# A change to a kernel

A Trainium2 kernel in raw Bass for eight cores. Each change is traced through the code before it is run; then its result is given, and at the end why.

## The inputs

From the reference program:

~~~python
D_MODEL = 1024
BATCH = 8
SEQ = 4096
DEPTH = 2
N_EVEN = (DEPTH + 1) // 2
N_ODD = DEPTH // 2
RMS_EPS = 1e-5
LN_EPS = 1e-5
D_FF = 4 * D_MODEL
GM_WIDTH = D_MODEL
GM_GROUPS = 8
GM_CH = GM_WIDTH // GM_GROUPS
GM_CHUNK = 128
SSM_D_INNER = D_MODEL
SSM_HEADDIM = 64
SSM_HEADS = SSM_D_INNER // SSM_HEADDIM
SSM_GROUPS = 4
SSM_STATE = 128
SSM_CONV = 4
SSD_CHUNK = 128
SSM_CONV_DIM = SSM_D_INNER + 2 * SSM_GROUPS * SSM_STATE
IN_EVEN = 2 * GM_WIDTH + SSM_D_INNER + SSM_CONV_DIM + SSM_HEADS
MIX_EVEN = GM_WIDTH + SSM_D_INNER
ATTN_HEADS = 16
ATTN_KV_HEADS = 2
ATTN_HEAD_DIM = 64
ATTN_WINDOW = 128
ATTN_BLOCK = ATTN_WINDOW
QKV_DIM = (ATTN_HEADS + 2 * ATTN_KV_HEADS) * ATTN_HEAD_DIM
kernel_name = "hybrid_gmlp_ssd_swa_sinks"
def setup_inputs(seed: int = 0) -> dict:
    key = jax.random.key(seed)
    ks = jax.random.split(key, 24)
    nrm = jax.random.normal
    f32 = jnp.float32
    dt0 = jnp.exp(jax.random.uniform(ks[10], (N_EVEN, SSM_HEADS), f32, np.log(1e-3), np.log(1e-1)))
    return {
        "x": nrm(ks[0], (BATCH, SEQ, D_MODEL), f32),
        "norm_mix_g": 1.0 + 0.02 * nrm(ks[1], (DEPTH, D_MODEL), f32),
        "norm_mlp_g": 1.0 + 0.02 * nrm(ks[2], (DEPTH, D_MODEL), f32),
        "final_norm_g": 1.0 + 0.02 * nrm(ks[3], (D_MODEL,), f32),
        "w_in_even": nrm(ks[4], (N_EVEN, D_MODEL, IN_EVEN), f32) * D_MODEL ** -0.5,
        "w_out_even": nrm(ks[5], (N_EVEN, MIX_EVEN, D_MODEL), f32) * MIX_EVEN ** -0.5,
        "gm_ln_g": 1.0 + 0.02 * nrm(ks[6], (N_EVEN, GM_WIDTH), f32),
        "gm_ln_b": 0.02 * nrm(ks[7], (N_EVEN, GM_WIDTH), f32),
        "gm_w_s": nrm(ks[8], (N_EVEN, GM_GROUPS, GM_CHUNK, GM_CHUNK), f32) * 0.5 * GM_CHUNK ** -0.5,
        "gm_b_s": 1.0 + 0.02 * nrm(ks[9], (N_EVEN, GM_GROUPS, GM_CHUNK), f32),
        "ssm_conv_w": nrm(ks[11], (N_EVEN, SSM_CONV, SSM_CONV_DIM), f32) * SSM_CONV ** -0.5,
        "ssm_conv_b": 0.02 * nrm(ks[12], (N_EVEN, SSM_CONV_DIM), f32),
        "ssm_dt_bias": dt0 + jnp.log(-jnp.expm1(-dt0)),
        "ssm_a_log": jnp.log(jax.random.uniform(ks[13], (N_EVEN, SSM_HEADS), f32, 1.0, 16.0)),
        "ssm_d": 1.0 + 0.1 * nrm(ks[14], (N_EVEN, SSM_HEADS), f32),
        "ssm_norm_g": 1.0 + 0.02 * nrm(ks[15], (N_EVEN, SSM_D_INNER), f32),
        "w_qkv": nrm(ks[16], (N_ODD, D_MODEL, QKV_DIM), f32) * D_MODEL ** -0.5,
        "b_qkv": 0.02 * nrm(ks[17], (N_ODD, QKV_DIM), f32),
        "w_o": nrm(ks[18], (N_ODD, ATTN_HEADS * ATTN_HEAD_DIM, D_MODEL), f32) * (ATTN_HEADS * ATTN_HEAD_DIM) ** -0.5,
        "b_o": 0.02 * nrm(ks[19], (N_ODD, D_MODEL), f32),
        "attn_sinks": 0.5 * nrm(ks[20], (N_ODD, ATTN_HEADS), f32),
        "w_up": nrm(ks[21], (DEPTH, D_MODEL, D_FF), f32) * D_MODEL ** -0.5,
        "w_down": nrm(ks[22], (DEPTH, D_FF, D_MODEL), f32) * D_FF ** -0.5,
    }
~~~

## The kernel

This version passes the check below. Parts that the changes do not touch are left out, as marked.

~~~python
import numpy as np
from contextlib import ExitStack
import concourse.bass as bass
import concourse.mybir as mybir
from concourse.bass_utils import run_bass_kernel_spmd
F32 = mybir.dt.float32
BF16 = mybir.dt.bfloat16
AF = mybir.ActivationFunctionType
ALU = mybir.AluOpType
AX = mybir.AxisListType
PP_GMIX0, PP_GMLP0, PP_GMIX1, PP_GMLP1 = 0, 8, 16, 24
PP_CONVW, PP_CONVB, PP_BQ, PP_BK, PP_NG, PP_LNG, PP_LNB = 32, 96, 112, 120, 121, 129, 137
# ... lines 13 to 24 left out
    def at(self, t, k=0):
        return self.sem, (t * self.per + k + 1) * self.unit
    def inc(self, t, k=0):
        assert self.given == t * self.per + k, (self.given, t, k)
        self.given += 1
        return self.sem, self.unit
# ... lines 31 to 50 left out
    for oc in range(16):
# ... lines 52 to 106 left out
        self.NT, self.nb, self.nw, self.twice = NT, nb, nw, twice
# ... lines 108 to 128 left out
def norm_order(NT):
    seq = [("a", 0, c) for c in range(4)]
    for t in range(NT):
        seq += [("b", t, c) for c in range(4)] + [("c", t, c) for c in range(4)]
        if t + 1 < NT:
# ... lines 134 to 143 stand in the diff
        return nc.dram_tensor(name, shape, dt, kind=kind).ap()
    def sb(name, shape, dt):
        return st.enter_context(nc.sbuf_tensor(name, shape, dt))
    def sig(name, per, unit=1):
        return Sig(nc, st, name, per, unit)
# ... lines 149 to 185 left out
    yTm = sb("yTm", [128, 8, 512], BF16)
    yTd = sb("yTd", [128, 8, 512], BF16)
# ... lines 188 to 190 left out
    ys = [sb("ys%d" % i, [128, 1024], BF16) for i in range(2)]
# ... lines 192 to 197 left out
    ident_bf = sb("ident_bf", [128, 128], BF16)
# ... lines 199 to 224 left out
    K = 1024
# ... lines 226 to 242 left out
    xcT = sview(8 * K, [16, 512], BF16)
    wT = [sview(8 * K + i * 4 * K, [16, 128], BF16) for i in range(2)]
    xtok = sview(24 * K, [4, 1024], BF16)
    mixB = sview(24 * K, [4, 8, 128], BF16)
    Btok = sview(32 * K, [4, 512], BF16)
    sz = sview(36 * K, [4, 1024], BF16)
# ... lines 249 to 256 left out
    aoT = sview(8 * K, [4, 8, 128], BF16)
    Pb = [sview(16 * K + i * K, [2, 256], BF16) for i in range(2)]
    PT = [sview(18 * K + i * K, [4, 128], BF16) for i in range(2)]
    attn = [sview(20 * K + i * 2 * K, [1024], BF16) for i in range(2)]
# ... lines 261 to 270 left out
    def bank16(b):
        return pairs[b // 2][:].bitcast(BF16)[:, (b % 2) * 1024:(b % 2 + 1) * 1024]
# ... lines 273 to 302 left out
    g_eps = sig("g_eps", 1)
# ... lines 304 to 317 stand in the diff
    p_sg = sig("p_sg", 16)
# ... lines 319 to 339 stand in the diff
    a_bo = sig("a_bo", 4)
# ... lines 341 to 347 stand in the diff
    v_co = sig("v_co", 5)
# ... lines 349 to 352 left out
    v_dt = sig("v_dt", 8)
# ... lines 354 to 356 left out
    v_wt = sig("v_wt", 16)
# ... lines 358 to 364 stand in the diff
    v_nm = sig("v_nm", 32)
    v_pt = sig("v_pt", 32)
# ... lines 367 to 369 left out
    v_at = sig("v_at", 4)
# ... lines 371 to 388 left out
    def ready_d(t, b):
        if t == 0 and b in SCALE_D:
            return d_scaled.at(SCALE_D.index(b))
        k = slots_d.slot(t, b)
        return d_cast[k].at(slots_d.cast(t, b)) if slots_d.is_cast(t, b) else d_fill[k].at(slots_d.fill(t, b))
    def kept_m(t, b):
# ... lines 395 to 400 stand in the diff
        if b < M_WOUT:
# ... lines 402 to 404 left out
        if b < M_KV:
            return p_mu[0].at(t, mlp_last_unit(b - M_MLP, 0))
        if b == M_KV:
            return p_q.at(t, 1)
# ... lines 409 to 421 left out
    def sync_program(sp):
        sp.dma_start(out=pp[:], in_=pp_d[:, :]).then_inc(*c_in[0].inc(0))
        sp.dma_start(out=bc[:, :, BC_BV:], in_=bc_d[:, BC_BV:].partition_broadcast(128)).then_inc(*c_in[1].inc(0))
        for c in range(4):
            sp.dma_start(out=h[0][:, c, :], in_=x_d[c * 128:(c + 1) * 128, :]).then_inc(*x0_in[c].inc(0))
        sp.dma_start(out=wdt_f, in_=w_in_d[:, 5120:5136].rearrange("(kc p) c -> p kc c", p=128)).then_inc(*c_in[4].inc(0))
        sp.dma_start(out=gmw_ld, in_=gmw_d.rearrange("g t s -> t g s")).then_inc(*c_in[2].inc(0))
        sp.dma_start(out=bs_f.unsqueeze(1), in_=gmb_d.partition_broadcast(128)).then_inc(*c_in[3].inc(0))
        sp.dma_start(out=bc[:, :, 0:BC_BV], in_=bc_d[:, 0:BC_BV].partition_broadcast(128)).then_inc(*c_in[5].inc(0))
# ... lines 431 to 434 left out
        def load_h(t):
# ... lines 436 to 438 left out
            sp.dma_start(out=h[t % 2][:], in_=x_d[t * 512:(t + 1) * 512, :].rearrange("(c p) d -> p c d", p=128)).then_inc(*h_in.inc(t - 1))
        def store_out(t):
            for c in range(4):
                sp.wait_ge(*v_fo.at(t, c))
                sp.dma_start(out=out_d[t * 512 + c * 128:t * 512 + (c + 1) * 128, :], in_=h[t % 2][:, c, :]).then_inc(*o_out[c].inc(t))
        def keep_m(t, b):
            if slots_m.is_kept(t, b):
                sp.wait_ge(*ready_m(t, b))
                k, n = slots_m.slot(t, b), 8 * cols_m[b]
                sp.dma_start(out=wscr_m[b, :, 0:n], in_=ring_m[k][:, 0:n]).then_inc(*m_kept[k].inc(slots_m.keep(t, b)))
        def keep_d(t, b):
            if slots_d.is_kept(t, b):
                sp.wait_ge(*ready_d(t, b))
                k = slots_d.slot(t, b)
                sp.dma_start(out=wscr_d[b], in_=ring_d[k][:]).then_inc(*d_kept[k].inc(slots_d.keep(t, b)))
        def refill_m(t, b):
            nxt = slots_m.after(t, b)
            if nxt and not slots_m.is_cast(*nxt):
                b2 = nxt[1]
                sp.wait_ge(*kept_m(1 if b2 in TWICE_M else 0, b2))
                if slots_m.is_kept(t, b):
                    sp.wait_ge(*kept_m(t, b))
                sp.wait_ge(*used_m(t, b))
                k, n = slots_m.slot(*nxt), 8 * cols_m[b2]
                sp.dma_start(out=ring_m[k][:, 0:n], in_=wscr_m[b2, :, 0:n]).then_inc(*m_fill[k].inc(slots_m.fill(*nxt)))
        def refill_d(t, b):
            nxt = slots_d.after(t, b)
            if nxt and not slots_d.is_cast(*nxt):
                b2 = nxt[1]
                sp.wait_ge(*kept_d(1 if b2 in TWICE_D else 0, b2))
                if slots_d.is_kept(t, b):
                    sp.wait_ge(*kept_d(t, b))
# ... lines 471 to 476 stand in the diff
                keep_d(t, b)
            if u == mlp_last_unit(b, 1):
                refill_d(t, b)
        for t in range(NT):
# ... lines 481 to 486 stand in the diff
                    for u in SIDE[name]:
# ... lines 488 to 503 left out
        for c in range(4):
            sp.wait_ge(*o_out[c].at(NT - 1))
    def pool_program(pool):
# ... lines 507 to 581 left out
        for t in range(NT):
            for name in NAMES:
# ... lines 584 to 591 left out
                elif name[0] == "g":
# ... lines 593 to 596 left out
                elif name[0] == "s":
                    tc, g = int(name[1]) - 1, int(name[2])
                    if g == 0:
# ... lines 600 to 606 stand in the diff
                    if g == 1:
# ... lines 608 to 613 left out
                    if g == 3:
                        pool.wait_ge(*v_pa.at(t, tc))
# ... lines 616 to 619 left out
                elif name == "bd":
# ... lines 621 to 623 left out
                    for c in range(4):
                        pool.wait_ge(*v_ny.at(nidx["c", t, c]))
# ... lines 626 to 641 left out
        final(NT - 1, 3)
# ... lines 643 to 657 stand in the diff
            if L:
# ... lines 659 to 661 left out
                elif t + 1 < NT and u - u % 2 in NEXT_WO:
                    pe.wait_ge(*v_wp.at(t + 1, 2 * NEXT_WO.index(u - u % 2) + u % 2))
                elif u >= 2:
# ... lines 665 to 670 left out
            if u == mlp_first_unit(blk, L):
# ... lines 672 to 678 stand in the diff
                else:
                    if r == 8:
                        pe.wait_ge(*a_hid[L].at(t, 8 * q + k))
                    m = pe.matmul(bk, lhsT=hid[:, k, what[1] * 128:(what[1] + 1) * 128], rhs=w[:, k, :], start=k == 0, stop=k == 7)
            m.then_inc(*p_mu[L].inc(t, u))
# ... lines 684 to 687 left out
        for c in range(4):
            norm_t("a", 0, c, free=v_nyt.at(c - 1) if c else None)
        for t in range(NT):
            for oc in range(16):
                w = view_m(t, M_XBC + oc // 4)
# ... lines 693 to 719 stand in the diff
                w = view_m(t, M_Z + n)
# ... lines 721 to 726 left out
                    pe.wait_ge(*a_z.at(t, i - 4))
# ... lines 728 to 751 stand in the diff
                        pe.transpose(out=bank(6 + g // 4)[:, (g % 4) * 128:(g % 4 + 1) * 128], in_=gmw_ld[:, g, :], identity=ident_f).then_inc(*gm_tr.inc(g))
# ... lines 753 to 758 left out
            for i in range(8):
# ... lines 760 to 763 left out
                for k in range(8):
                    m = pe.matmul(bank(i % 4), lhsT=w[:, k, (i % 4) * 128:(i % 4 + 1) * 128], rhs=yTm[:, k, :], start=k == 0, stop=k == 7)
# ... lines 766 to 772 stand in the diff
                        m = pe.matmul(bank(4)[:, 64 + tc * 16:64 + (tc + 1) * 16], lhsT=triu_f[:, 127:128].to_broadcast([128, 128]), rhs=dtA3[:, tc, 0:16], start=True, stop=True)
# ... lines 774 to 788 left out
            def gates(tc):
                cs = slice(tc * 128, (tc + 1) * 128)
                if tc:
                    pe.wait_ge(*v_wt.at(t, 4 * tc - 1))
                else:
                    pe.wait_ge(*a_v.at(t, 4))
                    pe.wait_ge(*a_xc.at(t, 15))
# ... lines 796 to 798 left out
            def decay(tc, g):
                cs = slice(tc * 128, (tc + 1) * 128)
# ... lines 801 to 804 left out
                pe.matmul(bank(1).rearrange("p (a b) -> p a b", b=128), lhsT=ident_bf[:], rhs=mneg[:].unsqueeze(1).to_broadcast([128, 4, 128]), start=True, stop=False)
                for hh in range(4):
                    m = pe.matmul(bank(1)[:, hh * 128:(hh + 1) * 128], lhsT=sel[:, 4 * g + hh:4 * g + hh + 1].to_broadcast([96, 128]), rhs=aS[:, cs], start=False, stop=hh == 3)
                m.then_inc(*p_sg.inc(t, i))
            def back(tc, g):
                cs = slice(tc * 128, (tc + 1) * 128)
# ... lines 811 to 818 stand in the diff
                        m = pe.matmul(o, lhsT=identD[:, hd, :], rhs=xtok[:, tc, hd * 64:(hd + 1) * 64], start=False, stop=True)
                    m.then_inc(*p_y.inc(t, tc))
                if g == 1:
                    if tc or t:
                        pe.wait_ge(*(g_pb.at(t, tc - 1) if tc else g_pb.at(t - 1, 3)))
                    pe.wait_ge(*(v_pa.at(t, tc - 1) if tc else v_gm.at(t, 7)))
                    for g2 in range(4):
                        m = pe.matmul(pairs[2][:, g2 * 256:(g2 + 1) * 256], lhsT=xcT[:, 12 + g2, cs], rhs=prev_bf[:, g2 * 256:(g2 + 1) * 256], start=True, stop=True)
                    m.then_inc(*p_z.inc(t, tc))
                if g == 2:
                    pe.wait_ge(*v_t.at(t, 3 * tc))
                    pe.wait_ge(*g_xw.at(t, tc))
# ... lines 831 to 842 stand in the diff
                if g % 2 == 0:
# ... lines 844 to 853 left out
            for s in range(1, 5):
                for g in range(4):
                    if s < 4:
                        decay(s, g)
# ... lines 858 to 865 stand in the diff
                    if tc == 0:
# ... lines 867 to 869 left out
                    if i == 0:
                        pe.wait_ge(*v_wt.at(t, 15))
                        pe.wait_ge(*g_gm.at(t, 7))
                    elif i == 2:
# ... lines 874 to 896 stand in the diff
            pt(t, "bd")
            norm_t("c", t, 3)
            w = view_m(t, M_KV)
# ... lines 900 to 906 stand in the diff
            pe.wait_ge(*v_mu[0].at(t, 60))
            for k in range(8):
                m = pe.matmul(bank(0), lhsT=w[:, k, 0:128], rhs=yTm[:, k, :], start=k == 0, stop=k == 7)
            m.then_inc(*p_q.inc(t, 1))
            pt(t, "kv")
            def query(i):
# ... lines 913 to 919 left out
                for k in range(8):
                    m = pe.matmul(bank(6 + i % 2), lhsT=w[:, k, (i % 4) * 128:(i % 4 + 1) * 128], rhs=yTm[:, k, :], start=k == 0, stop=k == 7)
                m.then_inc(*p_q.inc(t, 2 + i))
                pt(t, "q%d" % i)
            def project(tc, n):
                w = view_m(t, M_WO + n)
# ... lines 926 to 932 stand in the diff
                    pe.wait_ge(*(v_wp.at(0, 2 * (tc - 1) + n) if tc else a_q.at(0, 7 + n)))
# ... lines 934 to 945 stand in the diff
                if n < 32:
                    tc, hd, e = heads(n)
                    cs = slice(tc * 128, (tc + 1) * 128)
                    bk = bank(n % 2)
                    if n >= 2:
                        pe.wait_ge(*a_p.at(t, 2 * (n - 2) + 1))
# ... lines 952 to 957 left out
                    for i in range(2):
                        m = pe.matmul(bk[:, i * 256:(i + 1) * 256], lhsT=qT[64 * e:64 * e + 64, hd - 8 * e + i, cs], rhs=kT[64 * e:64 * e + 64, tc * 128:tc * 128 + 256], start=False, stop=i == 1)
                    m.then_inc(*p_sc.inc(t, n))
                if n >= 2:
                    i = n - 2
# ... lines 963 to 969 stand in the diff
                    m.then_inc(*p_pv.inc(t, i))
                if 0 <= n - 1 < 32:
# ... lines 972 to 1006 stand in the diff
        act.wait_ge(*c_in[1].at(0))
        act.activation(out=aneg[:], in_=bcv(BC_ALOG, 16), func=AF.Exp).then_inc(*set_act.inc(0))
        def norm_sq(q, t, c):
            i = nidx[q, t, c]
# ... lines 1011 to 1013 left out
            else:
# ... lines 1015 to 1021 stand in the diff
            if what[0] == "up":
                bk = bank(6 + u % 2 if L else u % 4)
                if L:
                    act.wait_ge(*p_mu[1].at(t, u))
# ... lines 1026 to 1029 left out
                act.activation(out=hid[:, what[1], :], in_=bk, func=AF.Square).then_inc(*a_hid[L].inc(t, 8 * q + what[1]))
# ... lines 1031 to 1051 left out
        for t in range(NT):
            def conv_in(oc):
                act.wait_ge(*p_in.at(t, oc))
                if oc >= 4:
                    act.wait_ge(*a_xc.at(t, oc - 4))
                act.activation(out=acc[oc % 4], in_=bank(oc % 4), func=AF.Identity, bias=ppc(PP_CONVB + oc), scale=ppc(PP_CONVW + 48 + oc)).then_inc(*a_cv.inc(t, oc))
            def conv_out(oc):
                act.wait_ge(*v_cv.at(t, 4 * oc + 3))
                act.activation(out=xcT[:, oc, :], in_=acc[oc % 4], func=AF.Silu).then_inc(*a_xc.inc(t, oc))
            for oc in range(16):
# ... lines 1062 to 1066 left out
                pt(t, "cv%d" % oc)
# ... lines 1068 to 1070 left out
            for i in range(8):
# ... lines 1072 to 1083 stand in the diff
                    if t == 0:
                        act.wait_ge(*gm_r.at(7))
                    act.wait_ge(*v_dt.at(t, 1))
# ... lines 1087 to 1089 left out
                    act.wait_ge(*v_dt.at(t, 6))
# ... lines 1091 to 1107 left out
            def exps(tc, g):
# ... lines 1109 to 1112 left out
                if i >= 2:
                    act.wait_ge(*v_wt.at(t, i - 2))
# ... lines 1115 to 1163 left out
            act.wait_ge(*p_q.at(t, 1))
# ... lines 1165 to 1168 left out
            def query(i):
                act.wait_ge(*p_q.at(t, 2 + i))
# ... lines 1171 to 1174 left out
            for n in range(34):
                held(t)
                if n < 32:
# ... lines 1178 to 1182 left out
                    for i in range(2):
                        act.activation(out=Pb[n % 2][:, i, :], in_=bank(n % 2)[:, i * 256:(i + 1) * 256], func=AF.Exp, bias=sl[:, 1, hd + i:hd + i + 1], scale=0.125, accum_out=sl[:, 2, hd + i:hd + i + 1]).then_inc(*a_p.inc(t, 2 * n + i))
                if n >= 8 and n % 8 == 0:
# ... lines 1186 to 1195 stand in the diff
                    norm_sq("d", t, n // 32)
                pt(t, "at%d" % n)
                if n < 5:
# ... lines 1199 to 1206 stand in the diff
                if i == 2:
# ... lines 1208 to 1215 left out
    def vector_program(dve):
# ... lines 1217 to 1229 left out
        def norm_y(q, t, c):
            i = nidx[q, t, c]
            src = xs[c % 2] if q == "a" and t else h[t % 2][:, c, :]
# ... lines 1233 to 1242 stand in the diff
            v.then_inc(*s)
        def scale_m(b):
            dve.wait_ge(*m_cast[b % NWM].at(b // NWM))
            scale(view_m(0, b), gain_m[b], m_scaled.inc(SCALE_M.index(b)))
        def scale_d(b):
            dve.wait_ge(*d_cast[b % NWD].at(b // NWD))
            scale(view_d(0, b), 24, d_scaled.inc(SCALE_D.index(b)))
# ... lines 1250 to 1252 left out
        def unit(t, u, L):
# ... lines 1254 to 1262 left out
            dve.wait_ge(*p_mu[L].at(t, u))
            if what[0] == "up":
                dve.tensor_scalar(out=bk, in0=bk, scalar1=0.0, scalar2=None, op0=ALU.max).then_inc(*v_mu[L].inc(t, u))
            else:
                if r == 8:
                    dve.wait_ge(*(added(t, 16 * q - 1, L) if q else v_wp.at(t, 7) if L else v_wo.at(t, 7)))
                hv = h[t % 2][:, what[1], what[2] * 512:(what[2] + 1) * 512]
                dve.tensor_tensor(out=hv, in0=bk, in1=hv, op=ALU.add).then_inc(*v_mu[L].inc(t, 8 * q + r - 8 if L else u))
# ... lines 1271 to 1296 left out
        for t in range(NT):
            for oc in range(16):
# ... lines 1299 to 1312 left out
                if oc == 12:
                    dve.wait_ge(*p_dt.at(t))
                    dve.tensor_tensor(out=dts[:, 0, :].rearrange("p (c h) -> p c h", h=16), in0=bank(5)[:, 0:64].rearrange("p (c h) -> p c h", h=16), in1=bcv(BC_DTB, 16).unsqueeze(1).to_broadcast([128, 4, 16]), op=ALU.add).then_inc(*v_dt.inc(t, 0))
# ... lines 1316 to 1323 stand in the diff
                    return pp[:, PP_CONVW + 16 * k:PP_CONVW + 16 * (k + 1)].unsqueeze(2).to_broadcast([128, 16, n])
# ... lines 1325 to 1348 left out
            for i in range(8):
                if i == 0:
                    dve.wait_ge(*a_dt.at(t, 1))
                    dve.scalar_tensor_tensor(out=dts[:, 4, :], in0=dts[:, 0, :], scalar=0.0, in1=dts[:, 3, :], op0=ALU.max, op1=ALU.add).then_inc(*v_dt.inc(t, 2))
                    dve.wait_ge(*v_dt.at(t, 2))
                    for r in range(3):
                        dve.tensor_tensor(out=dtA3[:, :, 32 * r:32 * r + 16], in0=dts[:, 4, :].rearrange("p (c h) -> p c h", h=16), in1=aneg[:].unsqueeze(1).to_broadcast([128, 4, 16]), op=ALU.mult).then_inc(*v_dt.inc(t, 3 + r))
# ... lines 1356 to 1378 left out
            for i in range(8):
# ... lines 1380 to 1386 left out
                elif tc:
                    layernorm(tc - 1)
                pt(t, "v%d" % i)
            layernorm(3)
# ... lines 1391 to 1402 stand in the diff
                    dve.wait_ge(*g_gm.at(t, g - 2))
                dve.scalar_tensor_tensor(out=acc[g % 2].rearrange("p (c t) -> p c t", t=128), in0=bank(4 + g % 2).rearrange("p (c t) -> p c t", t=128), scalar=ppc(PP_LNG + g), in1=gmR[:, g, :].unsqueeze(1).to_broadcast([128, 4, 128]), op0=ALU.mult, op1=ALU.add).then_inc(*v_gm.inc(t, g))
                if g == 0:
                    dve.wait_ge(*a_dt.at(t, 3))
                    dve.tensor_tensor(out=dts[:, 9, :], in0=dts[:, 9, :], in1=dts[:, 4, :], op=ALU.mult).then_inc(*v_dt.inc(t, 7))
# ... lines 1408 to 1410 left out
            for s in range(1, 5):
                tc = s - 1
                y_ = t1[tc % 2]
                for g in range(4):
                    if s < 4:
                        weights(s, g)
                    if g == 1:
                        dve.wait_ge(*p_z.at(t, tc))
                        dve.wait_ge(*a_dt.at(t, 5))
                        if tc >= 2:
                            dve.wait_ge(*a_bo.at(t, tc - 2))
                        dve.tensor_tensor(out=hs(y_), in0=hs(pairs[2][:]), in1=bc16(dts[:, 7, tc * 16:(tc + 1) * 16]), op=ALU.mult).then_inc(*v_t.inc(t, 3 * tc))
                    if g == 2:
                        dve.wait_ge(*v_t.at(t, 3 * tc))
                        dve.wait_ge(*p_y.at(t, tc))
                        dve.tensor_tensor(out=y_, in0=pairs[1][:], in1=y_, op=ALU.add).then_inc(*v_t.inc(t, 3 * tc + 1))
                        dve.wait_ge(*v_t.at(t, 3 * tc + 1))
                        dve.tensor_tensor(out=y_, in0=y_, in1=sz[:, tc, :], op=ALU.mult).then_inc(*v_t.inc(t, 3 * tc + 2))
                    if g == 3:
# ... lines 1430 to 1437 stand in the diff
            for tc in range(4):
                if tc:
                    norm_y("b", t, tc - 1)
                for n in range(2):
# ... lines 1442 to 1451 stand in the diff
            norm_e("b", t, 3)
            for u in range(64):
# ... lines 1454 to 1464 stand in the diff
            pt(t, "bd")
            norm_e("c", t, 3)
            dve.wait_ge(*p_q.at(t, 0))
# ... lines 1468 to 1479 left out
            for n in range(34):
# ... lines 1481 to 1491 left out
                if 0 <= n - 1 < 32:
# ... lines 1493 to 1496 left out
                    dve.tensor_copy(out=PT[i % 2], in_=bank16(2 + i % 2)[:, 0:512].rearrange("p (a b) -> p a b", b=128)).then_inc(*v_pt.inc(t, i))
                if n >= 9 and n % 8 == 1:
# ... lines 1499 to 1503 left out
                    dve.wait_ge(*a_p.at(t, 16 * tc + 15))
                    dve.tensor_tensor(out=sl[:, 5, :], in0=sl[:, 4, :], in1=sl[:, 2, :], op=ALU.add).then_inc(*v_sm.inc(t, tc))
                    dve.wait_ge(*v_sm.at(t, tc))
                    dve.reciprocal(out=sl[:, 5, :], in_=sl[:, 5, :]).then_inc(*v_rc.inc(t, tc))
# ... lines 1508 to 1521 stand in the diff
                if n < 5:
                    pt(t, "q%d" % (n + 3))
            for i in range(5):
# ... lines 1525 to 1527 left out
                if i == 1:
# ... lines 1529 to 1546 stand in the diff
        if NT == 1:
# ... lines 1548 to 1596 left out
~~~

## The check

Each version is built for the chip and then run in the instruction-level simulator with its race detector on. The run must end, and the outputs must be finite and agree with the reference within bounds. A version can fail by a data race, a semaphore race, a deadlock, NaN or inf, wrong values, a read of memory that it has not written, or a refusal by the build. The simulator fills memory that was never written with NaN and refuses most reads of bytes that still belong to an earlier tile.

## Change 1, to the kernel above

~~~diff
--- before.py
+++ after.py
@@ -134,10 +134,14 @@
             seq += [("a", t + 1, c) for c in range(4)]
         seq += [("d", t, c) for c in range(4)]
     return {k: i for i, k in enumerate(seq)}
+def by_dma(q, t, c):
+    return (q == "a" and t > 0) or (q == "b" and c < 3) or (q == "c" and c < 2) or q == "d"
 def build(NT=8):
     nc = bass.Bass("TRN2", target_bir_lowering=False)
     st = ExitStack()
     nidx = norm_order(NT)
+    turned = [[k for k in sorted(nidx, key=nidx.get) if nidx[k] % 2 == i and by_dma(*k)] for i in range(2)]
+    by_pe = [k for k in sorted(nidx, key=nidx.get) if not by_dma(*k)]
     slots_m = Slots(NT, NBM, NWM, TWICE_M)
     slots_d = Slots(NT, NBD, NWD, TWICE_D)
     def dram(name, shape, dt, kind):
@@ -304,14 +308,15 @@
     v_ny = sig("v_ny", 1)
     p_nt = sig("p_nt", 1)
     v_nyt = sig("v_nyt", 1)
+    y_tr = [sig("y_tr%d" % i, 1, 16) for i in range(2)]
+    x_tr = sig("x_tr", 12, 16)
+    b_tr = [sig("b_tr%d" % i, 1, 16) for i in range(4)]
     p_mu = [sig("p_mu%d" % i, 64) for i in range(2)]
     v_mu = [sig("v_mu0", 64), sig("v_mu1", 32)]
     a_hid = [sig("a_hid%d" % i, 32) for i in range(2)]
     a_rl = sig("a_rl", 32)
     p_in = sig("p_in", 40)
     p_dt = sig("p_dt", 1)
-    p_xt = sig("p_xt", 4)
-    p_bt = sig("p_bt", 2)
     p_ac = sig("p_ac", 2)
     p_gm = sig("p_gm", 8)
     p_cb = sig("p_cb", 4)
@@ -319,21 +324,18 @@
     p_y = sig("p_y", 4)
     p_z = sig("p_z", 4)
     p_s = sig("p_s", 4)
-    p_bo = sig("p_bo", 4)
     p_wo = sig("p_wo", 8)
     p_q = sig("p_q", 10)
     p_sc = sig("p_sc", 32)
     p_pt = sig("p_pt", 32)
     p_pv = sig("p_pv", 32)
-    p_ao = sig("p_ao", 4)
+    p_ao = sig("p_ao", 1)
     p_wp = sig("p_wp", 8)
     a_cv = sig("a_cv", 16)
     a_xc = sig("a_xc", 16)
     a_z = sig("a_z", 8)
     a_u = sig("a_u", 8)
     a_v = sig("a_v", 8)
-    a_xt = sig("a_xt", 4)
-    a_bt = sig("a_bt", 2)
     a_dt = sig("a_dt", 6)
     a_e = sig("a_e", 16)
     a_sq = sig("a_sq", 4)
@@ -341,7 +343,8 @@
     a_q = sig("a_q", 9)
     a_p = sig("a_p", 64)
     a_es = sig("a_es", 4)
-    a_ao = sig("a_ao", 4)
+    a_ao = sig("a_ao", 1)
+    ao_tr = [sig("ao_tr%d" % i, 1, 16) for i in range(3)]
     a_fs = sig("a_fs", 4)
     v_cv = sig("v_cv", 64)
     v_tl = sig("v_tl", 16)
@@ -358,7 +361,6 @@
     v_t = sig("v_t", 12)
     v_pa = sig("v_pa", 4)
     g_rg = sig("g_rg", 4)
-    v_mb = sig("v_mb", 4)
     v_wo = sig("v_wo", 8)
     v_v = sig("v_v", 1)
     v_mx = sig("v_mx", 32)
@@ -395,6 +397,14 @@
         return m_kept[slots_m.slot(t, b)].at(slots_m.keep(t, b))
     def kept_d(t, b):
         return d_kept[slots_d.slot(t, b)].at(slots_d.keep(t, b))
+    def turned_at(q, t, c):
+        k = q, t, c
+        if by_dma(*k):
+            return y_tr[nidx[k] % 2].at(turned[nidx[k] % 2].index(k))
+        return v_nyt.at(by_pe.index(k))
+    def rows_read(i):
+        k = [x for x in nidx if nidx[x] == i][0]
+        return turned_at(*k) if by_dma(*k) else p_nt.at(by_pe.index(k))
     def used_m(t, b):
         if b < M_V:
             return p_in.at(t, 4 * b + 3)
@@ -471,6 +481,42 @@
                 sp.wait_ge(*used_d(t, b))
                 k = slots_d.slot(*nxt)
                 sp.dma_start(out=ring_d[k][:], in_=wscr_d[b2]).then_inc(*d_fill[k].inc(slots_d.fill(*nxt)))
+        def turn(q, t, c):
+            i = nidx[q, t, c]
+            sp.wait_ge(*v_ny.at(i))
+            if q == "a":
+                sp.wait_ge(*p_q.at(t - 1, 9))
+            elif q == "b":
+                sp.wait_ge(*v_wt.at(t, 15))
+                sp.wait_ge(*p_s.at(t, 3))
+            elif q == "c":
+                sp.wait_ge(*p_mu[0].at(t, 55))
+            elif t:
+                sp.wait_ge(*p_mu[1].at(t - 1, 55))
+            yT = yTd if q == "d" else yTm
+            sp.dma_start_transpose(out=yT[:, :, c * 128:(c + 1) * 128], in_=ys[i % 2][:]).then_inc(*y_tr[i % 2].inc(turned[i % 2].index((q, t, c))))
+        def turns(t, name):
+            if name[:2] == "cv" and 1 <= int(name[2:]) <= 12:
+                j = int(name[2:]) - 1
+                sp.wait_ge(*a_xc.at(t, j))
+                out = xtok[:, :, j * 128:(j + 1) * 128] if j < 8 else Btok[:, :, (j - 8) * 128:(j - 7) * 128]
+                sp.dma_start_transpose(out=out, in_=xcT[:, j, :]).then_inc(*x_tr.inc(t, j))
+            if name in ("s23", "s33", "s43", "wo1"):
+                tc = ("s23", "s33", "s43", "wo1").index(name)
+                sp.wait_ge(*a_bo.at(t, tc))
+                sp.dma_start_transpose(out=mixB[:, tc, :, :], in_=sz[:, tc, :]).then_inc(*b_tr[tc].inc(t))
+            if name in ("wo1", "wo2", "wo3"):
+                turn("b", t, int(name[2]) - 1)
+            if name in ("b61", "b63"):
+                turn("c", t, int(name[1:]) // 2 - 30)
+            if name in ("at10", "at18", "at26"):
+                tc = int(name[2:]) // 8 - 1
+                sp.wait_ge(*v_at.at(t, tc))
+                sp.dma_start_transpose(out=aoT[:, tc, :, :], in_=attn[tc % 2][:]).then_inc(*ao_tr[tc].inc(t))
+            if name in ("at7", "at15", "at23", "at31") and t + 1 < NT:
+                turn("a", t + 1, int(name[2:]) // 8)
+            if name in ("at33", "tl1", "tl2", "tl3"):
+                turn("d", t, ("at33", "tl1", "tl2", "tl3").index(name))
         def side(t, u):
             b = mlp_unit(u, 1)[1]
             if u == mlp_first_unit(b, 1):
@@ -481,6 +527,7 @@
             for name in NAMES:
                 for b in FIRST[name]:
                     keep_m(t, b)
+                turns(t, name)
                 for b in LAST[name]:
                     refill_m(t, b)
                 if t:
@@ -600,7 +647,7 @@
                         if tc == 0:
                             pool.wait_ge(*p_in.at(t, 39))
                             pool.wait_ge(*v_dt.at(t, 7))
-                        pool.wait_ge(*a_xt.at(t, tc))
+                            pool.wait_ge(*x_tr.at(t, 11))
                         if tc >= 2:
                             pool.wait_ge(*p_s.at(t, tc - 2))
                         pool.tensor_tensor(out=hs(xw[tc % 2]), in0=hs(xtok[:, tc, :]), in1=bc16(dts[:, 9, tc * 16:(tc + 1) * 16]), op=ALU.mult).then_inc(*g_xw.inc(t, tc))
@@ -643,15 +690,15 @@
     def tensor_program(pe):
         pe.wait_ge(*set_pool.at(2))
         def norm_t(q, t, c, free=None):
-            i = nidx[q, t, c]
+            i, p = nidx[q, t, c], by_pe.index((q, t, c))
             pe.wait_ge(*v_ny.at(i))
             if free:
                 pe.wait_ge(*free)
-            if i >= 2:
-                pe.wait_ge(*v_nyt.at(i - 2))
+            if p >= 2:
+                pe.wait_ge(*v_nyt.at(p - 2))
             for j in range(8):
-                m = pe.transpose(out=bank16(3 if q == "a" else 4 + i % 2)[:, j * 128:(j + 1) * 128], in_=ys[i % 2][:, j * 128:(j + 1) * 128], identity=ident_bf[:])
-            m.then_inc(*p_nt.inc(i))
+                m = pe.transpose(out=bank16(3 if q == "a" else 4 + p % 2)[:, j * 128:(j + 1) * 128], in_=ys[i % 2][:, j * 128:(j + 1) * 128], identity=ident_bf[:])
+            m.then_inc(*p_nt.inc(p))
         def unit(t, u, L):
             q, blk, what = mlp_unit(u, L)
             r = u % 16
@@ -672,7 +719,8 @@
                 pe.wait_ge(*ready)
             yT = yTd if L else yTm
             if u == 0:
-                pe.wait_ge(*v_nyt.at(nidx["d" if L else "b", t, 3]))
+                for c in range(4):
+                    pe.wait_ge(*turned_at("d" if L else "b", t, c))
             for k in range(8):
                 if what[0] == "up":
                     m = pe.matmul(bk, lhsT=w[:, k, (r % 4) * 128:(r % 4 + 1) * 128], rhs=yT[:, k, :], start=k == 0, stop=k == 7)
@@ -693,27 +741,26 @@
                 if oc % 4 == 0:
                     pe.wait_ge(*ready_m(t, M_XBC + oc // 4))
                 if oc == 0:
-                    pe.wait_ge(*v_nyt.at(nidx["a", t, 3]))
+                    for c in range(4):
+                        pe.wait_ge(*turned_at("a", t, c))
                 if oc >= 4:
                     pe.wait_ge(*v_cv.at(t, 4 * (oc - 4) + 3))
                     pe.wait_ge(*v_tl.at(t, oc - 4))
                 elif t:
-                    pe.wait_ge(*(a_p.at(t - 1, 61), a_p.at(t - 1, 63), v_pt.at(t - 1, 30), a_ao.at(t - 1, 3))[oc])
+                    pe.wait_ge(*(a_p.at(t - 1, 61), a_p.at(t - 1, 63), v_pt.at(t - 1, 30), a_ao.at(t - 1))[oc])
                 for k in range(8):
                     m = pe.matmul(bank(oc % 4), lhsT=w[:, k, (oc % 4) * 128:(oc % 4 + 1) * 128], rhs=yTm[:, k, :], start=k == 0, stop=k == 7)
                 m.then_inc(*p_in.inc(t, oc))
                 if oc == 10:
                     if t:
-                        pe.wait_ge(*v_nyt.at(nidx["d", t - 1, 3]))
+                        pe.wait_ge(*turned_at("d", t - 1, 3))
                     else:
                         pe.wait_ge(*set_dve.at(1))
-                        pe.wait_ge(*v_nyt.at(nidx["a", 0, 3]))
+                        pe.wait_ge(*turned_at("a", 0, 3))
                     for tc in range(4):
                         for k in range(8):
                             m = pe.matmul(bank(5)[:, tc * 16:(tc + 1) * 16], lhsT=yTm[:, k, tc * 128:(tc + 1) * 128], rhs=wdt[:, k, :], start=k == 0, stop=k == 7)
                     m.then_inc(*p_dt.inc(t))
-                if t and oc == 1:
-                    norm_t("d", t - 1, 3)
                 pt(t, "cv%d" % oc)
             for i in range(8):
                 n, tc = divmod(i, 4)
@@ -728,24 +775,6 @@
                 for k in range(8):
                     m = pe.matmul(bank(i % 4), lhsT=yTm[:, k, tc * 128:(tc + 1) * 128], rhs=w[:, k, :], start=k == 0, stop=k == 7)
                 m.then_inc(*p_in.inc(t, 16 + i))
-                if i == 0:
-                    pe.wait_ge(*v_dt.at(t, 0))
-                if i < 4:
-                    cs = slice(i * 128, (i + 1) * 128)
-                    pe.wait_ge(*a_xc.at(t, 7))
-                    if i >= 2:
-                        pe.wait_ge(*a_xt.at(t, i - 2))
-                    for j in range(8):
-                        m = pe.transpose(out=bank16(4 + i % 2)[:, j * 128:(j + 1) * 128], in_=xcT[:, j, cs], identity=ident_bf[:])
-                    m.then_inc(*p_xt.inc(t, i))
-                elif i < 6:
-                    pe.wait_ge(*a_xc.at(t, 11))
-                    pe.wait_ge(*a_xt.at(t, i - 2))
-                    for c in range(2):
-                        cs = slice((2 * (i - 4) + c) * 128, (2 * (i - 4) + c + 1) * 128)
-                        for g in range(4):
-                            m = pe.transpose(out=bank16(4 + i % 2)[:, (4 * c + g) * 128:(4 * c + g + 1) * 128], in_=xcT[:, 8 + g, cs], identity=ident_bf[:])
-                    m.then_inc(*p_bt.inc(t, i - 4))
                 if t == 0 and i == 2:
                     pe.wait_ge(*c_in[2].at(0))
                     for g in range(8):
@@ -766,7 +795,6 @@
                 m.then_inc(*p_in.inc(t, 24 + i))
                 if i == 4:
                     pe.wait_ge(*v_dt.at(t, 5))
-                    pe.wait_ge(*a_bt.at(t, 1))
                     for tc in range(4):
                         pe.matmul(bank(4)[:, tc * 16:(tc + 1) * 16], lhsT=triu_f[:], rhs=dtA3[:, tc, 0:16], start=True, stop=True)
                     for tc in range(4):
@@ -811,8 +839,8 @@
                 if g == 0:
                     pe.wait_ge(*v_wt.at(t, 4 * tc + 3))
                     pe.wait_ge(*(v_t.at(t, 3 * (tc - 1) + 1) if tc else a_v.at(t, 7)))
-                    if tc >= 2:
-                        pe.wait_ge(*v_mb.at(t, tc - 2))
+                    if tc == 0:
+                        pe.wait_ge(*x_tr.at(t, 11))
                     for hd in range(16):
                         o = pairs[1][:, hd * 64:(hd + 1) * 64]
                         pe.matmul(o, lhsT=wT[tc % 2][:, hd, :], rhs=xtok[:, tc, hd * 64:(hd + 1) * 64], start=True, stop=False)
@@ -831,12 +859,6 @@
                     for g2 in range(4):
                         m = pe.matmul(pairs[2][:, g2 * 256:(g2 + 1) * 256], lhsT=Btok[:, tc, g2 * 128:(g2 + 1) * 128], rhs=xw[tc % 2][:, g2 * 256:(g2 + 1) * 256], start=True, stop=True)
                     m.then_inc(*p_s.inc(t, tc))
-            def gated(tc):
-                pe.wait_ge(*a_bo.at(t, tc))
-                pe.wait_ge(*v_t.at(t, 3 * min(tc + 1, 3) + 1))
-                for j in range(8):
-                    m = pe.transpose(out=bank16(2)[:, j * 128:(j + 1) * 128], in_=sz[:, tc, j * 128:(j + 1) * 128], identity=ident_bf[:])
-                m.then_inc(*p_bo.inc(t, tc))
             for g in range(8):
                 if g == 0:
                     gates(0)
@@ -858,8 +880,6 @@
                     back(s - 1, g)
                     if s < 4 and g == 0:
                         gates(s)
-                    if s >= 2 and g == 3:
-                        gated(s - 2)
                     pt(t, "s%d%d" % (s, g))
             for tc in range(4):
                 for n in range(2):
@@ -874,23 +894,18 @@
                         pe.wait_ge(*v_t.at(t, 10))
                     elif i >= 3:
                         pe.wait_ge(*v_wo.at(t, i - 3))
-                    pe.wait_ge(*v_mb.at(t, tc))
+                    if n == 0:
+                        pe.wait_ge(*b_tr[tc].at(t))
                     for k in range(16):
                         w = view_m(t, M_WOUT + 2 * n + k // 8)
                         a = guT[:, k, tc * 128:(tc + 1) * 128] if k < 8 else mixB[:, tc, k - 8, :]
                         m = pe.matmul(bank((0, 1, 3)[i % 3]), lhsT=a, rhs=w[:, k % 8, :], start=k == 0, stop=k == 15)
                     m.then_inc(*p_wo.inc(t, i))
-                if tc == 1:
-                    gated(3)
-                if tc:
-                    norm_t("b", t, tc - 1, free=v_pa.at(t, 3))
                 pt(t, "wo%d" % tc)
             pt(t, "ab")
-            norm_t("b", t, 3)
+            norm_t("b", t, 3, free=v_pa.at(t, 3))
             for u in range(64):
                 unit(t, u, 0)
-                if u in (61, 63):
-                    norm_t("c", t, (u - 61) // 2)
                 pt(t, "b%d" % u)
             pt(t, "bc")
             norm_t("c", t, 2)
@@ -900,7 +915,7 @@
             pe.wait_ge(*ready_m(t, M_KV))
             pe.wait_ge(*v_mu[0].at(t, 61))
             for tc in range(4):
-                pe.wait_ge(*v_nyt.at(nidx["c", t, max(tc, 2)]))
+                pe.wait_ge(*turned_at("c", t, tc))
                 for k in range(8):
                     m = pe.matmul(bank(1)[:, tc * 128:(tc + 1) * 128], lhsT=yTm[:, k, tc * 128:(tc + 1) * 128], rhs=w[:, k, 128:256], start=k == 0, stop=k == 7)
             m.then_inc(*p_q.inc(t, 0))
@@ -926,7 +941,7 @@
                 if tc == 0:
                     pe.wait_ge(*ready_m(t, M_WO + n))
                 if n == 0:
-                    pe.wait_ge(*a_ao.at(t, tc))
+                    pe.wait_ge(*(ao_tr[tc].at(t) if tc < 3 else a_ao.at(t)))
                 if t:
                     pe.wait_ge(*hidden_free(t - 1, NEXT_WO[tc] - 2 + n, 1))
                 else:
@@ -934,12 +949,12 @@
                 for k in range(8):
                     m = pe.matmul(bank(6 + n), lhsT=aoT[:, tc, k, :], rhs=w[:, k, :], start=k == 0, stop=k == 7)
                 m.then_inc(*p_wp.inc(t, 2 * tc + n))
-            def heads_t(tc):
-                pe.wait_ge(*v_at.at(t, tc))
-                pe.wait_ge(*v_pt.at(t, 8 * tc + 9 if tc < 3 else 31))
+            def heads_t():
+                pe.wait_ge(*v_at.at(t, 3))
+                pe.wait_ge(*v_pt.at(t, 31))
                 for j in range(8):
-                    m = pe.transpose(out=bank16(3)[:, j * 128:(j + 1) * 128], in_=attn[tc % 2][:, j * 128:(j + 1) * 128], identity=ident_bf[:])
-                m.then_inc(*p_ao.inc(t, tc))
+                    m = pe.transpose(out=bank16(3)[:, j * 128:(j + 1) * 128], in_=attn[1][:, j * 128:(j + 1) * 128], identity=ident_bf[:])
+                m.then_inc(*p_ao.inc(t))
             for i in range(3):
                 query(i)
             for n in range(34):
@@ -963,7 +978,7 @@
                     tc, hd, e = heads(i)
                     pe.wait_ge(*v_pt.at(t, i))
                     if i % 8 == 0:
-                        pe.wait_ge(*(v_at.at(t, tc - 1) if tc else v_nyt.at(nidx["c", t, 3])))
+                        pe.wait_ge(*(v_at.at(t, tc - 1) if tc else turned_at("c", t, 3)))
                     for x in range(2):
                         for hf in range(2):
                             m = pe.matmul(pairs[2][:, (hd + x) * 64:(hd + x + 1) * 64], lhsT=PT[i % 2][:, 2 * x + hf, :], rhs=vtok[:, tc + hf, e * 64:(e + 1) * 64], start=hf == 0, stop=hf == 1)
@@ -972,35 +987,22 @@
                     i = n - 1
                     pe.wait_ge(*a_p.at(t, 2 * i + 1))
                     pe.wait_ge(*(v_pt.at(t, i - 2) if i >= 2 else v_mu[0].at(t, 62 + i)))
-                    if i % 8 == 3 and i > 8:
-                        pe.wait_ge(*a_ao.at(t, i // 8 - 1))
-                    if i % 8 == 7 and t + 1 < NT:
-                        pe.wait_ge(*v_nyt.at(nidx["a", t + 1, i // 8]))
                     for e in range(2):
                         for hf in range(2):
                             m = pe.transpose(out=bank16(2 + i % 2)[:, (2 * e + hf) * 128:(2 * e + hf + 1) * 128], in_=Pb[i % 2][:, e, hf * 128:(hf + 1) * 128], identity=ident_bf[:])
                     m.then_inc(*p_pt.inc(t, i))
-                if n >= 11 and n % 8 == 3:
-                    heads_t(n // 8 - 1)
                 if n >= 13 and n % 8 in (5, 6):
                     project(n // 8 - 1, n % 8 - 5)
-                if n % 8 == 7 and t + 1 < NT:
-                    norm_t("a", t + 1, n // 8, free=v_pt.at(t, n - 2))
                 pt(t, "at%d" % n)
                 if n < 5:
                     query(n + 3)
             for i in range(5):
                 if i == 0:
-                    heads_t(3)
+                    heads_t()
                 if i == 1:
                     project(3, 0)
                     project(3, 1)
-                    norm_t("d", t, 0, free=v_at.at(t, 3))
-                    norm_t("d", t, 1)
                 pt(t, "tl%d" % i)
-                if i == 2:
-                    norm_t("d", t, 2)
-        norm_t("d", NT - 1, 3)
         for u in range(64):
             unit(NT - 1, u, 1)
     def scalar_program(act):
@@ -1015,7 +1017,7 @@
                 act.wait_ge(*(v_wo.at(t, 2 * c + 1) if q == "b" else v_mu[0].at(t, 57 + 2 * c) if q == "c" else v_wp.at(t, 2 * c + 1)))
                 src = h[t % 2][:, c, :]
             if i >= 2:
-                act.wait_ge(*p_nt.at(i - 2))
+                act.wait_ge(*rows_read(i - 2))
             act.activation(out=ys[i % 2][:], in_=src, func=AF.Square, accum_out=nss[:, i % 4:i % 4 + 1]).then_inc(*a_nsq.inc(i))
         def unit(t, u, L):
             q, blk, what = mlp_unit(u, L)
@@ -1072,12 +1074,6 @@
                 n, tc = divmod(i, 4)
                 act.wait_ge(*p_in.at(t, 16 + i))
                 act.activation(out=sz[:, tc, n * 512:(n + 1) * 512], in_=bank(i % 4), func=AF.Silu).then_inc(*a_z.inc(t, i))
-                if i < 4:
-                    act.wait_ge(*p_xt.at(t, i))
-                    act.activation(out=xtok[:, i, :], in_=bank16(4 + i % 2), func=AF.Copy).then_inc(*a_xt.inc(t, i))
-                elif i < 6:
-                    act.wait_ge(*p_bt.at(t, i - 4))
-                    act.activation(out=Btok[:, 2 * (i - 4):2 * (i - 4) + 2, :], in_=bank16(4 + i % 2).rearrange("p (c n) -> p c n", n=512), func=AF.Copy).then_inc(*a_bt.inc(t, i - 4))
                 pt(t, "z%d" % i)
             for i in range(8):
                 if i == 0:
@@ -1186,10 +1182,6 @@
                     tc = n // 8 - 1
                     act.wait_ge(*v_sk.at(t, tc))
                     act.activation(out=ast[:, tc % 2, 4, :], in_=ast[:, tc % 2, 3, :], func=AF.Exp).then_inc(*a_es.inc(t, tc))
-                if n >= 11 and n % 8 == 3:
-                    tc = n // 8 - 1
-                    act.wait_ge(*p_ao.at(t, tc))
-                    act.activation(out=aoT[:, tc, :, :], in_=bank16(3).rearrange("p (j t) -> p j t", t=128), func=AF.Copy).then_inc(*a_ao.inc(t, tc))
                 if n % 8 == 4 and t + 1 < NT:
                     norm_sq("a", t + 1, n // 8)
                 if n in (30, 32):
@@ -1199,8 +1191,8 @@
                     query(n + 3)
             for i in range(5):
                 if i == 0:
-                    act.wait_ge(*p_ao.at(t, 3))
-                    act.activation(out=aoT[:, 3, :, :], in_=bank16(3).rearrange("p (j t) -> p j t", t=128), func=AF.Copy).then_inc(*a_ao.inc(t, 3))
+                    act.wait_ge(*p_ao.at(t))
+                    act.activation(out=aoT[:, 3, :, :], in_=bank16(3).rearrange("p (j t) -> p j t", t=128), func=AF.Copy).then_inc(*a_ao.inc(t))
                 if i == 2:
                     norm_sq("d", t, 2)
                 pt(t, "tl%d" % i)
@@ -1233,10 +1225,9 @@
             dve.wait_ge(*g_nrs.at(i))
             dve.tensor_scalar(out=ys[i % 2][:], in0=src, scalar1=nrs[:, i % 4:i % 4 + 1], scalar2=None, op0=ALU.mult).then_inc(*v_ny.inc(i))
         def norm_e(q, t, c):
-            i = nidx[q, t, c]
-            dve.wait_ge(*p_nt.at(i))
-            yT = yTd if q == "d" else yTm
-            dve.tensor_copy(out=yT[:, :, c * 128:(c + 1) * 128], in_=bank16(3 if q == "a" else 4 + i % 2).rearrange("p (j t) -> p j t", t=128)).then_inc(*v_nyt.inc(i))
+            p = by_pe.index((q, t, c))
+            dve.wait_ge(*p_nt.at(p))
+            dve.tensor_copy(out=yTm[:, :, c * 128:(c + 1) * 128], in_=bank16(3 if q == "a" else 4 + p % 2).rearrange("p (j t) -> p j t", t=128)).then_inc(*v_nyt.inc(p))
         def scale(w, base, s):
             for k in range(8):
                 v = dve.tensor_scalar(out=w[:, k, :], in0=w[:, k, :], scalar1=gains[:, base + k:base + k + 1], scalar2=None, op0=ALU.mult)
@@ -1316,8 +1307,6 @@
                 if oc == 13:
                     dve.wait_ge(*v_dt.at(t, 0))
                     dve.scalar_tensor_tensor(out=dts[:, 1, :], in0=dts[:, 0, :], scalar=-1.0, in1=dts[:, 0, :], op0=ALU.mult, op1=ALU.max).then_inc(*v_dt.inc(t, 1))
-                if t and oc == 1:
-                    norm_e("d", t - 1, 3)
                 pt(t, "cv%d" % oc)
             for i in range(8):
                 def tap(k, n):
@@ -1391,12 +1380,11 @@
             def weights(tc, g):
                 dve.wait_ge(*a_e.at(t, 4 * tc + g))
                 dve.wait_ge(*p_cb.at(t, tc))
+                if tc == 0 and g == 0:
+                    dve.wait_ge(*x_tr.at(t, 11))
                 if tc >= 2:
                     dve.wait_ge(*p_y.at(t, tc - 2))
                 dve.tensor_tensor(out=wT[tc % 2][:, 4 * g:4 * g + 4, :], in0=Eb[g % 2].rearrange("p (h l) -> p h l", l=128), in1=bank(0)[:, g * 128:(g + 1) * 128].unsqueeze(1).to_broadcast([128, 4, 128]), op=ALU.mult).then_inc(*v_wt.inc(t, 4 * tc + g))
-            def mixed(tc):
-                dve.wait_ge(*p_bo.at(t, tc))
-                dve.tensor_copy(out=mixB[:, tc, :, :], in_=bank16(2).rearrange("p (j t) -> p j t", t=128)).then_inc(*v_mb.inc(t, tc))
             for g in range(8):
                 dve.wait_ge(*p_gm.at(t, g))
                 if g >= 2:
@@ -1430,8 +1418,6 @@
                         dve.wait_ge(*p_s.at(t, tc))
                         dve.wait_ge(*g_pm.at(t, tc))
                         dve.tensor_tensor(out=prevT[:], in0=pairs[2][:], in1=prevT[:], op=ALU.add).then_inc(*v_pa.inc(t, tc))
-                        if tc:
-                            mixed(tc - 1)
                     pt(t, "s%d%d" % (s, g))
             if t:
                 dve.wait_ge(*h_in.at(t - 1))
@@ -1442,10 +1428,6 @@
                     dve.wait_ge(*p_wo.at(t, 2 * tc + n))
                     hv = h[t % 2][:, tc, n * 512:(n + 1) * 512]
                     dve.tensor_tensor(out=hv, in0=bank((0, 1, 3)[(2 * tc + n) % 3]), in1=hv, op=ALU.add).then_inc(*v_wo.inc(t, 2 * tc + n))
-                    if tc == 1 and n == 1:
-                        mixed(3)
-                if tc:
-                    norm_e("b", t, tc - 1)
                 pt(t, "wo%d" % tc)
             norm_y("b", t, 3)
             pt(t, "ab")
@@ -1454,11 +1436,8 @@
                 unit(t, u, 0)
                 if u in (60, 62):
                     norm_y("c", t, u // 2 - 30)
-                if u == 62:
-                    norm_e("c", t, 0)
                 pt(t, "b%d" % u)
             norm_y("c", t, 2)
-            norm_e("c", t, 1)
             pt(t, "bc")
             norm_y("c", t, 3)
             norm_e("c", t, 2)
@@ -1508,14 +1487,12 @@
                     dve.wait_ge(*v_rc.at(t, tc))
                     dve.wait_ge(*p_pv.at(t, 8 * tc + 7))
                     if tc >= 2:
-                        dve.wait_ge(*p_ao.at(t, tc - 2))
+                        dve.wait_ge(*ao_tr[tc - 2].at(t))
                     dve.tensor_tensor(out=hs(attn[tc % 2]), in0=hs(pairs[2][:]), in1=bc16(sl[:, 5, :]), op=ALU.mult).then_inc(*v_at.inc(t, tc))
                 if n >= 14 and n % 8 in (6, 7):
                     project(n // 8 - 1, n % 8 - 6)
                 if n % 8 == 6 and t + 1 < NT:
                     norm_y("a", t + 1, n // 8)
-                if n % 8 == 7 and t + 1 < NT:
-                    norm_e("a", t + 1, n // 8)
                 if n == 32:
                     norm_y("d", t, 0)
                 pt(t, "at%d" % n)
@@ -1529,18 +1506,12 @@
                     held(t)
                     project(3, 0)
                     project(3, 1)
-                    if t:
-                        dve.wait_ge(*p_mu[1].at(t - 1, 55))
-                    norm_e("d", t, 0)
-                    norm_e("d", t, 1)
                 if i == 2:
                     norm_y("d", t, 2)
                 pt(t, "tl%d" % i)
                 if i == 2:
                     held(t)
-                    norm_e("d", t, 2)
                     norm_y("d", t, 3)
-        norm_e("d", NT - 1, 3)
         if NT >= 2:
             for c in range(4):
                 final(NT - 2, c)
~~~

### Trace

1. Hunks in order.
- `by_dma`, `turned`, `by_pe`: split the norm sequence between SP transposes and PE transposes.
- Semaphores: new `y_tr[2]`, `x_tr` (12 per tile), `b_tr[4]`, `ao_tr[3]`; `p_xt`, `p_bt`, `p_bo`, `a_xt`, `a_bt`, `v_mb` removed; `p_ao`, `a_ao` become 1 per tile.
- `turned_at`, `rows_read`: wait helpers.
- SP: `turn` fills `yTm`/`yTd`; `turns` fills `xtok`, `Btok`, `mixB`, `aoT[:, 0..2]`.
- Pool: `xw` waits `x_tr`.
- PE: `norm_t` renumbered, banks 3/4/5; transposes of `xcT`, `sz`, most of `attn` and most `ys` removed.
- ACT: copies out of banks 4, 5 and 3 removed.
- DVE: `mixed` and most `norm_e` removed; `weights` waits `x_tr`; `attn` reuse waits `ao_tr`.

2. Are the transposes legal and right in shape? All are BF16, SBUF to SBUF, 128 partitions, issued from SP. `ys` [128,1024] goes to `[128,8,128]`; `xcT[:, j, :]` [128,512] goes to `xtok[:, :, 128j..]` = [128,4,128], token on partitions, matching the old layout. Destination starts are multiples of 256 bytes. The Trainium skill's DMA page says two transposing streams corrupt each other and that the plain transpose is HWDGE only; every one printed here sits on the single SP stream.

3. Do the counters agree with issue order? With t=0: `a` 0..3 are nidx 0..3, b 4..7, c 8..11, a(1) 12..15, d 16..19. SP issues b0,b1,b2 at wo1..wo3; c0 at b61 (61//2-30=0), c1 at b63; a(1,0..3) at at7,15,23,31; d0..3 at at33, tl1..tl3. This is nidx order, so each parity list increments 0,1,2... `by_pe` is a0..a3 (p 0..3), b3=4, c2=5, c3=6, then 7,8,9 for t=1, in PE and DVE order. At the last tile no `a` exists and `t + 1 < NT` guards it. The `Sig.inc` assertion holds.

4. Can an intermediate DMA count pass a wait early? `x_tr` has twelve transfers possibly in flight, but every waiter asks `x_tr.at(t, 11)`, which is (12t+12)*16, the full total. The next tile's first transfer needs `a_xc(t+1,0)`, far later. On `y_tr`, transfer i+2 needs `v_ny(i+2)`, after `a_nsq(i+2)`, which waits `rows_read(i)`, so one parity is serial. `b_tr` and `ao_tr` have one transfer per tile. No partial sum satisfies a wait.

5. `ys` reuse: c1 (nidx 9) waits on b3 through `p_nt`; a(1,0) (12) on c2 through `p_nt`; d0 (16) on a(1,2) through `y_tr`. Each names the actual reader.

6. `yTm` write-after-read. Turn b waits `p_s(t,3)`, later on PE than the last `p_in` (39); matmuls complete in order. Turn c waits `p_mu[0](t,55)`, the last up unit (48..55). Turn a waits `p_q(t-1,9)`, query 7. Turn d waits `p_mu[1](t-1,55)`. Readers wait all four columns: `turned_at` at u==0, at oc==0 and per tc at `KV`. The Q matmuls follow the V matmuls that waited c0..c3.

7. `xcT` against `wT`. `wT` is bytes 8K..16K, the same as `xcT` chunks 0..7, which SP now reads. `weights(0,0)` is the first write of `wT` in a tile and waits `x_tr.at(t, 11)`. The printed line closes this overlap.

8. `xtok` and `Btok` producers: transfer j waits `a_xc(t,j)`. Pool, PE back(0,0) and DVE each wait `x_tr` (11); later tc follow in their queues. PE's `Btok` read at g==2 comes after g==0.

9. `xtok` is now written at cv1..cv8 instead of z0..z3, and `Btok` at cv9..cv12 instead of z4/z5. Against last tile's `mixB`: `a_xc(t+1,0)` follows `p_in(t+1,0)`, after `p_wo(t,7)` on PE, which had waited `b_tr`. Could another view at 24K..36K live through cv, notably `gmw_ld`, read at z2 of t=0, or `bs_f`? Their addresses are in left-out lines; this stays open.

10. `mixB[:, tc]` is the same 2 KiB as `xtok[:, tc]`. The transfer waits only `a_bo(t,tc)`. PE's read is covered: the gate multiply `v_t(3tc+2)` follows `v_t(3tc+1)`, which waited `p_y(t,tc)`, provided `a_bo` follows the gate. The other reader is Pool's `xw`. Formerly `mixed(tc-1)` ran after `p_s(t,tc)`, which covers it. Now the cover must come through `a_bo`, whose predecessors (apparently `g_rg` from Pool) are left out. Not decidable from print.

11. PSUM. Bank 5 at oc==10 holds `p_dt`; the previous user is `pairs[2]` of attention, read by `v_at(t-1,3)`. PE waits that in `heads_t`. The removed `v_dt(0)` and `a_bt` waits protected banks 4/5; the next bank 4 write waits `v_dt(5)`, later on DVE than `v_dt(0)`. `norm_t("b", t, 3)` uses bank 4 or 5 and waits `v_pa(t,3)`. c2 takes the other bank; c3 waits `v_nyt(p-2)`.

12. Banks 2/3. Dropping `v_mb` from back(tc,0) leaves `v_t(3(tc-1)+1)`, the read of `pairs[1]`; nothing else uses bank 2 there now. In wo, i==2 waits `v_t(10)` before bank 3, and that also frees bank 2 for the MLP. In attention, bank 3 is only PT output, guarded by `v_pt(i-2)`; `heads_t` waits `v_pt(31)`, and the next tile's oc 3 waits `a_ao(t-1)`.

13. `attn` and `aoT`. `attn[0]` for tc=2 waits `ao_tr[0]`, `attn[1]` for tc=3 waits `ao_tr[1]`. `project(tc,0)` waits `ao_tr[tc]` for tc<3 and `a_ao` for 3. `heads_t` reads `attn[1]`, correct for tc=3. The last SP read, `ao_tr[2]`, is waited on by PE before the next tile's `xcT` chunks 12..15 cover 20K..24K.

14. Could SP stall the others? s23 waits `a_bo(0)`, which PE formerly waited on at s2,g3 before its `pt`; s33 and s43 follow suit. wo1 waits `a_bo(3)` and v_ny(b0); PE needs `b_tr[3]` only at wo3. b63 waits v_ny(c1), issued at u==62. at10 waits `v_at(0)` from n=9; at7 waits the `norm_y` of n=6; tl2 needs the `norm_y` before `pt` tl2. In each printed case the condition belongs to the same or an earlier name, and the refills after it wait for PE work of that name. No cycle appears.

15. Weighing: the printed waits close ring, bank and alias hazards consistently, with explicit new waits for `wT` and `attn`. The riskiest access is SP's early write over 24K..36K, `xtok`/`Btok` then `mixB`: step 8's `x_tr.at(t, 11)` closes its readers and `a_bo` must close `xw`. A failure, if any, would be a data race there. The forecast is a pass.

Verdict before the run: it passes the check (chance of passing: 70 in 100).

### Result

The version passed the check. It also gave the right result on a Trainium2 chip.

## Why change 1 passed

A near version failed with a data race:

~~~text
RaceCondition: Single-core race (core 0)
READ(yTm) without proper synchronization with prior op WRITE(yTm) that updates y_tr0 to 32, but this READ only waited on y_tr0 >= 16. The prior op is SDMA packets on HWDGE queue of SP (qSPDynamicHW) engines 0,1,2,3,4,5,6,7,8,9,10,11,12,13,14,15 (#40 on engine 0).
Prior Instruction I-37967 :  SP DmaTransposeAnt out=[dt.bfloat16@yTm_set+256:[[4096, 128], [512, 8], [1, 128]]] in=[dt.bfloat16@ys0_set:[[1024, 128], [1, 1024]]] tile_src_rows=16 tile_src_cols=128  update:S[y_tr0]+=16
[cut]
~~~

From that version to this one:

~~~diff
--- before.py
+++ after.py
@@ -720,5 +720,6 @@
             yT = yTd if L else yTm
             if u == 0:
-                pe.wait_ge(*turned_at("d" if L else "b", t, 3))
+                for c in range(4):
+                    pe.wait_ge(*turned_at("d" if L else "b", t, c))
             for k in range(8):
                 if what[0] == "up":
@@ -741,5 +742,6 @@
                     pe.wait_ge(*ready_m(t, M_XBC + oc // 4))
                 if oc == 0:
-                    pe.wait_ge(*turned_at("a", t, 3))
+                    for c in range(4):
+                        pe.wait_ge(*turned_at("a", t, c))
                 if oc >= 4:
                     pe.wait_ge(*v_cv.at(t, 4 * (oc - 4) + 3))
@@ -914,5 +916,5 @@
             pe.wait_ge(*v_mu[0].at(t, 61))
             for tc in range(4):
-                pe.wait_ge(*turned_at("c", t, max(tc, 2)))
+                pe.wait_ge(*turned_at("c", t, tc))
                 for k in range(8):
                     m = pe.matmul(bank(1)[:, tc * 128:(tc + 1) * 128], lhsT=yTm[:, k, tc * 128:(tc + 1) * 128], rhs=w[:, k, 128:256], start=k == 0, stop=k == 7)
~~~

The easiest place to break is the PE read of `yTm`. Its four column blocks now have different producers: SP transposes on two semaphores, and DVE for b3.

The message's write starts at `yTm_set+256`, reads `ys0_set` and brings `y_tr0` to 32. That is `turn("b", 0, 2)`: b0 and b2 (`nidx` 4 and 6) are the first two transfers of even parity. The message does not print the reader; it is likely PE's MLP unit 0 in tile 0.

The near version waited only `turned_at("d" if L else "b", t, 3)`, which for b3 is `v_nyt`. Behind that, ACT's `rows_read` orders b0 (`y_tr0` 16) and b1 (`y_tr1` 16), but not b2. In this version `for c in range(4)` adds `y_tr0` >= 32.

The V matmul loop changed too: with `max(tc, 2)`, tc=1 waited only c2's `v_nyt`. DVE issues `norm_e("c", t, 2)` after `norm_y("c", t, 3)`, whose `g_nrs` wait should follow ACT's wait for c1 (Pool's lines are left out), so c1 was probably ordered already. Now the wait is direct, `turned_at("c", t, tc)`. At `oc == 0` the extra waits look redundant for a(t,2), because ACT's norm of d0 had already waited for it before `a_p` 63.

The code decides the case, together with the Trainium skill's DMA page: DMAs through one queue are not ordered, and only a transfer's full count means that its data landed. How the near version behaves on a chip: not run.

The trace in hindsight. The forecast was right. Step 6 decided it: "Readers wait all four columns", with steps 3 and 4 showing that each `y_tr` count names one finished transfer. The final step nevertheless ranked the early `xtok`/`Btok`/`mixB` writes as riskiest and did not single out the `yTm` waits that the near version lacked.



Step 9 (what else lives at 24K to 36K) and step 10 (`a_bo` covering Pool's `xw` read) rested on left-out lines. The pass shows no race there in the simulator; for the chip there is only the right result reported.

To carry over. When one producer of a buffer's blocks is split between a compute engine and DMAs on several semaphores, check that each reader waits for every block it reads, directly or through a traced chain; the last block's wait need not cover the one before it.
